# A change to a kernel

A Trainium2 kernel in raw Bass. Each change is traced through the code before it is run; then its result is given, and at the end why.

## The inputs

From the reference program:

~~~python
D_MODEL = 1024
BATCH = 1
SEQ = 256
DEPTH = 2
HEAD_DIM = 64
N_HEADS = D_MODEL // HEAD_DIM
N_HEADS_A = N_HEADS // 4
N_HEADS_B = N_HEADS // 4
N_HEADS_C = N_HEADS - N_HEADS_A - N_HEADS_B
WIDTH_A = N_HEADS_A * HEAD_DIM
WIDTH_B = N_HEADS_B * HEAD_DIM
WIDTH_C = N_HEADS_C * HEAD_DIM
DIFF_DIM = HEAD_DIM // 2
ROPE_THETA = 500000.0
ROPE_FRACTION = 4
Q_BLOCK = 128
MOBA_BLOCK = 256
MOBA_TOPK = 3
MOBA_Q_CHUNK = 32
DILATED_PATTERNS = ((128, 1), (512, 4), (2048, 16))
SW_BLOCK = 128
D_FF = ((8 * D_MODEL // 3 + 255) // 256) * 256
CONV_WIDTH = 3
EPS = 1e-6
NEG_INF = -1e30
DEPTH_2 = 1
SSM_WIDTH = D_MODEL // 2
SSM_GROUP = 16
SSM_GROUPS = SSM_WIDTH // SSM_GROUP
SSM_STATE = 64
DT_MIN = 1e-3
DT_MAX = 1e-1
ATTN_HEADS = 8
ATTN_KV_HEADS = 2
ATTN_WIDTH = ATTN_HEADS * HEAD_DIM
IDX_HEADS = 8
IDX_DIM = 32
TOPK_MAX = 256
ROPE_THETA_2 = 10000.0
NEG_BIG = -1e30
PEER_HEADS = 8
PEER_KEYS = 128
PEER_EXPERTS = PEER_KEYS * PEER_KEYS
PEER_KEY_DIM = 128
PEER_TOPK = 16
def setup_inputs(seed=0):
    out = dict(first_inputs(seed))
    for name, value in second_inputs(seed + 1).items():
        if name != "x":
            out[name + "_2"] = value
    return out
def setup_inputs(seed=0):
    import zlib
    import numpy as np
    out = dict(_drawn_inputs(seed))
    spreads = {}
    factors = {'a_re_2': 200.0,
     'norm_f_g_2': 22.961,
     'a_im_2': 32.4,
     'log_dt_2': 34.992,
     'b_re_2': 35.432,
     'b_im_2': 35.992,
     'c_re_2': 38.952,
     'c_im_2': 38.976}
    for name, (base, spread) in spreads.items():
        noise = np.random.default_rng([zlib.crc32(name.encode()), seed]).standard_normal(out[name].shape)
        drawn = base * np.exp(spread * noise) if base else spread * noise
        out[name] = __import__('jax').numpy.asarray(drawn.astype(out[name].dtype))
    for name, factor in factors.items():
        out[name] = (out[name] * factor).astype(out[name].dtype)
    return out
~~~

## The kernel

This version passes the check below. Parts that the changes do not touch are left out, as marked.

~~~python
import math
from contextlib import ExitStack
import numpy as np
import concourse.bass as bass
from concourse import mybir
F32 = mybir.dt.float32
F32R = mybir.dt.float32r
I32 = mybir.dt.int32
U32 = mybir.dt.uint32
BF16 = mybir.dt.bfloat16
ALU = mybir.AluOpType
ACTF = mybir.ActivationFunctionType
AX = mybir.AxisListType.X
EPS = 1e-6
NEG = -1e30
TAKEN = -3e38
MAGIC = 12582912.0
TWO_PI = 6.283185307179586
C1 = 6.28125
C2 = float(np.float32(TWO_PI - C1))
C3 = TWO_PI - C1 - C2
SIN_SCALE = 6.283185
DEPTH = 2
NTILE = 22
LAM_INIT = [0.8 - 0.6 * math.exp(-0.3 * layer) for layer in range(DEPTH)]
K_ID, K_IOTA, K_MC, K_MD, K_CA, K_SA, K_CI, K_SI, K_INV, K_T = 0, 128, 256, 768, 1280, 1344, 1408, 1440, 1472, 1484
K_W = K_T + 256
S_CONV = 0
S_LAM = S_CONV + 2 * 176
S_GD = S_LAM + 256
S_DSK = S_GD + 128
S_LDT = S_DSK + 4
S_ARE = S_LDT + 16
S_AIM = S_ARE + 16
S_W = S_AIM + 16
class Signal:
    def __init__(self, sem, name, step=1):
        self.sem, self.name, self.step, self.n, self.values = sem, name, step, 0, {}
    def up(self, *events):
        self.n += self.step
        for ev in events:
            self.values[ev] = self.n
        return self.sem
class Engine:
    def __init__(self, e, counting):
        self.e, self.counting, self.met = e, counting, {}
    def wait_ge(self, signal, *events):
        if not events:
            value = signal.n
        elif self.counting:
            value = 0
        else:
            value = max(signal.values[ev] for ev in events)
        if value > self.met.get(signal.name, 0):
            self.met[signal.name] = value
            self.e.wait_ge(signal.sem, value)
class Count:
    def then_inc(self, sem, n):
        return self
    def op(self, *args, **kwargs):
        return self
# ... lines 62 to 65 left out
def tcols(t):
    return slice(t * 128, (t + 1) * 128)
ALLC = slice(0, 256)
def program(nc, x_d, pos_d, consts_d, smalls_d, win_d, wout_d, wup_d, wdown_d, rows_d, wu_d, wqkv_d, wqk_d, wga_d, wsm_d,
            wglu_d, wsu_d, wau_d, wout2_d, wpq_d, keys_d, ut_d, vt_d, out_d, spill_d):
    with ExitStack() as ctx:
        def scoped(where, name, n, dt=F32):
            return where.enter_context(nc.sbuf_tensor(name, [128, n], dt))
# ... lines 74 to 105 left out
        BT = scoped(sc_2, "BT", 1024)[:, :].rearrange("p (j i s) -> p j i s", j=2, i=4)
# ... lines 107 to 117 left out
        banks = [ctx.enter_context(nc.psum_tensor(f"bank{i}", [128, 512], F32)) for i in range(8)]
        def signal(name, step=1):
            return Signal(ctx.enter_context(nc.semaphore(name)), name, step)
        pe_out, act_out, dve_out, pool_out = [signal(n) for n in ("pe_out", "act_out", "dve_out", "pool_out")]
# ... lines 122 to 127 left out
        plan, first = [], {}
        def stage(name, units):
            first[name] = len(plan)
            plan.extend(units)
        def quarters(w):
            return [(w[:, h * 1024:h * 1024 + 1024], 1024, True) for h in range(w.shape[1] // 1024)]
        for L in range(DEPTH):
            stage(("row", "n", L), [(rows_d[L], 1024, False)])
            stage(("win", L), sum([quarters(win_d[L, n]) for n in range(6)], []))
            stage(("wout", L), sum([quarters(wout_d[L, n]) for n in range(2)], []))
            stage(("row", "f", L), [(rows_d[2 + L], 1024, False)])
            stage(("wup", L), [(wup_d[L, f], 1024, True) for f in range(2 * NTILE)])
            stage(("wdown", L), [(wdown_d[L, f], 1024, True) for f in range(NTILE)])
        stage(("row", "g"), [(rows_d[4], 1024, False)])
        stage(("row", "n", 2), [(rows_d[5], 1024, False)])
        stage("wu", [(wu_d[n], 1024, True) for n in range(4)])
        stage("wqkv", quarters(wqkv_d[0]) + quarters(wqkv_d[1]))
        stage("wqk", [(wqk_d, 320, True)])
        stage("wga", sum([quarters(wga_d[n]) for n in range(4)], []))
        stage("wglu", [(wglu_d[n], 1024, True) for n in range(2)])
        stage("wsu", quarters(wsu_d[0]) + quarters(wsu_d[1]))
        stage("wau", quarters(wau_d[0]) + quarters(wau_d[1]))
        stage("wout2", quarters(wout2_d[0]) + quarters(wout2_d[1]))
        stage(("row", "f", 2), [(rows_d[6], 1024, False)])
        stage("wpq", [(wpq_d[n], 1024, True) for n in range(16)])
        stage("keys", [(keys_d[:, h * 1024:h * 1024 + 1024], 1024, False) for h in range(2)])
        n_early = len(plan)
        stage("ut", [(ut_d[n], 1024, True) for n in range(128)])
        stage("vt", [(vt_d[n], 1024, True) for n in range(128)])
        stage(("row", "o"), [(rows_d[7], 1024, False)])
        n_units = len(plan)
        slot = [i % 6 if i < n_early else (i - n_early) % 4 for i in range(n_units)]
        held, halves_of, before, halved = [], [], {}, {}
        for i in range(n_units):
            held.append(before.get(slot[i]))
            halves_of.append(halved.get(slot[i]))
            before[slot[i]] = i
            if plan[i][2]:
                halved[slot[i]] = i
        until, a = [], 0
        for i in range(n_units):
            while a < n_units and (held[a] is None or held[a] < i):
                a += 1
            until.append(a - 1)
        J_SEL = (29, 58)
        J_GATE, N_GR = 60, 64
        lower = []
        for i in range(n_units):
            d2 = first["wga"] - 8 <= i < first["wglu"] - 2
            if first["ut"] <= i < first["ut"] + J_GATE:
                lower.append("p")
            elif first["ut"] <= i < first["vt"]:
                lower.append("d")
            elif i >= first["ut"]:
                lower.append("dp"[i % 2])
            elif i >= first["wpq"]:
                lower.append("dp"[i % 2])
            elif i >= first["wglu"] - 2:
                lower.append("p")
            elif d2:
                lower.append("d")
            else:
                L = 0 if i < first["row", "n", 1] else 1
                if first["row", "n", L] + 7 <= i < first["wdown", L] - 5 and not (L == 0 and i < first["win", 0] + 6):
                    lower.append("ddp"[i % 3])
                elif first["wdown", L] <= i < first["wdown", L] + 14:
                    lower.append("p")
                elif first["wdown", L] + 14 <= i < first["wdown", L] + NTILE:
                    lower.append("d")
                else:
                    lower.append("dp"[i % 2])
        def raw_of(i):
            return raws[slot[i]][:, 0:plan[i][1]]
        def high_of(i):
            return whs[slot[i]][:, 0:plan[i][1]]
        def low_of(i):
            return wls[slot[i]][:, 0:plan[i][1]]
        def lo_out(i):
            return dve_lo if lower[i] == "d" else pool_lo
        def unit_pair(i, k, kt, cols):
            return [w.rearrange("p (k c) -> p k c", k=kt)[:, k, cols] for w in (high_of(i), low_of(i))]
        def used_by(i):
            return dve_out if plan[i][0] is not None and not plan[i][2] and not first["keys"] <= i < n_early else pe_out
        x = xs[:, :].rearrange("p (t d) -> p t d", t=2)
        hTh = hh[:, :].rearrange("p (k t) -> p k t", k=8)
        hTl = hl[:, :].rearrange("p (k t) -> p k t", k=8)
        cosT = tab_s[:, 0:4096].rearrange("p (n t) -> p n t", n=16)
        sinT = tab_s[:, 4096:8192].rearrange("p (n t) -> p n t", n=16)
        tab_half = [tab_s[:, :].rearrange("p (a n t) -> p a n t", a=2, n=16)[:, :, 8 * i:8 * i + 8, :] for i in range(2)]
        sta_at = [0]
        def stat(n):
            sta_at[0] += n
            assert sta_at[0] <= 760
            return sta[:, sta_at[0] - n:sta_at[0]]
        def con(c, n):
            return con_s[:, c - 128:c - 128 + n]
        def sml(c, n):
            return sml_s[:, c:c + n]
        def hT(k, cols):
            return hTh[:, k, cols], hTl[:, k, cols]
# ... lines 228 to 254 left out
        NB = 4
# ... lines 256 to 307 left out
        H = H_s[:, :].rearrange("p (j t) -> p j t", j=128)
        R_AT = 16800
        assert R_AT >= K_W - 128 + S_W + 8192 + 6144
        r_at = [R_AT]
        def RT(n):
            r_at[0] += n
            assert r_at[0] <= 32768
            return H_s[:, r_at[0] - n:r_at[0]]
        pqT = RT(4096).rearrange("p (n t) -> p n t", n=16)
        S = RT(4096).rearrange("p (t n c) -> p t n c", t=2, n=16)
# ... lines 318 to 324 left out
        gt = RT(128).rearrange("p (h k) -> p h k", h=8)
        zs = RT(8)
        sel = RT(256).rearrange("p (a n) -> p a n", a=2)
        cand = RT(2048).rearrange("p (h c) -> p h c", h=8)
        oh = RT(2048).rearrange("p (h k j) -> p h k j", h=8, k=16)
        selG, sel1, sel2 = [xs[:, 256 * j:256 * j + 256] for j in range(3)]
        oneh = [xs[:, 768 + 256 * j:1024 + 256 * j] for j in range(5)] + [oh_s[:, 256 * j:256 * j + 256] for j in range(4)]
        oneh = [a.rearrange("p (s n) -> p s n", s=2) for a in oneh]
        N_OH = len(oneh)
        def gate_bank(g):
            return (2, 3, 6, 7)[g % 4]
        def hid_bank(j):
            return (0, 1, 4, 5)[j % 4]
        def gated_before(j):
            return min(max(j - J_GATE, 0), N_GR)
        bank_of = {}
        def ps(*item):
            return banks[bank_of[item]][:, :]
        def quad(bank, n=4):
            return bank[:, 0:n * 128].rearrange("p (k c) -> p k c", k=n)
        down_order = [(f, t) for f in range(NTILE - 4) for t in range(2)]
        down_order += [(f, t) for t in range(2) for f in range(NTILE - 4, NTILE)]
        att_steps = [[] for _ in range(24)]
        c = 0
        for k in range(8, 24):
            for _ in range(1 + k % 2):
                att_steps[k].append(c)
                c += 1
        N_ATT = len(maps1)
        def sp(q):
            for i in range(n_units):
                j = held[i]
                if j is not None and plan[j][2]:
                    q.wait_ge(lo_out(j), ("lo", j))
                elif j is not None:
                    q.wait_ge(used_by(j), ("used", j))
                q.e.dma_start(raw_of(i), plan[i][0]).then_inc(slot_in[slot[i]].up(("raw", i)), 16)
            for t in range(2):
                q.wait_ge(dve_out, ("fin", t))
                q.e.dma_start(out_d[tcols(t), :], x[:, t, :]).then_inc(out_sent.up(("out", t)), 16)
            q.wait_ge(out_sent, ("out", 0), ("out", 1))
        def pe(p):
            emptied, also = [None] * 8, [None] * 8
            turn = [0]
            def rot(of=range(8)):
                turn[0] += 1
                return list(of)[turn[0] % len(of)]
            def claim(b):
                if emptied[b]:
                    p.wait_ge(emptied[b][0], *emptied[b][1:])
                if also[b]:
                    p.wait_ge(also[b][0], *also[b][1:])
                    also[b] = None
            def mm(out, pairs):
                for i, (l, r) in enumerate(pairs):
                    m = p.e.matmul(out, l, r, start=i == 0, stop=i == len(pairs) - 1)
                return m
            def mm3(out, lhs, rhs, start, stop, ready=None):
                n = len(lhs)
                for i in range(n):
                    if ready:
                        ready(i)
                    for j, (a, b) in enumerate(((0, 0), (0, 1), (1, 0))):
                        m = p.e.matmul(out, lhs[i][a], rhs[i][b], start=start and i == 0 and j == 0, stop=stop and i == n - 1 and j == 2)
                return m
            def unit(i):
                if plan[i][2]:
                    p.wait_ge(lo_out(i), ("lo", i))
                else:
                    p.wait_ge(slot_in[slot[i]], ("raw", i))
            def turned(st, src, ncol, ts, after, of=range(8)):
                for t in ts:
                    for q in range(ncol // 4):
                        b = rot(of)
                        claim(b)
                        p.wait_ge(*after(t))
                        for k in range(4):
                            m = p.e.transpose(banks[b][:, k * 128:k * 128 + 128], src[:, t, (4 * q + k) * 128:(4 * q + k + 1) * 128], ids[:, :])
                        m.then_inc(pe_out.up(("T", st, t, q)), 1)
                        bank_of["T", st, t, q] = b
                        emptied[b] = (dve_out, ("hT", st, t, q))
            def by_tokens(tag, u0, n_slabs, cw, nu, kper, off, ready, empties, of=range(8), skew=(), between=None):
                for n in range(n_slabs):
                    bs = [rot(of), rot(of)]
                    order = [(h, t) for h in range(nu) for t in range(2)]
                    if n in skew:
                        order.sort(key=lambda ht: ht[1])
                    for h, t in order:
                        i, b = u0 + n * nu + h, bs[t]
                        if t == 0:
                            unit(i)
                        elif n in skew and h == 0 and between:
                            between()
                        if h == 0:
                            claim(b)
# ... lines 420 to 422 left out
                        if h == nu - 1:
                            bank_of[tag, n, t] = b
                            emptied[b] = empties(n, t)
                            m.then_inc(pe_out.up(("mm", tag, n, t), ("used", i) if t else None), 1)
                        elif t:
# ... lines 428 to 430 left out
            def by_features(tag, u0, n_slabs, kt, c2, off, ready, empties):
                for n in range(n_slabs):
                    i = u0 + n
                    unit(i)
                    for c in range(c2):
                        b = rot()
                        claim(b)
                        m = mm3(banks[b][:, 0:256], [unit_pair(i, k, kt, tcols(c)) for k in range(kt)],
                                [hT(off + k, ALLC) for k in range(kt)], True, True, ready)
                        bank_of[tag, c2 * n + c] = b
                        emptied[b] = empties(c2 * n + c)
                        m.then_inc(pe_out.up(("mm", tag, c2 * n + c), ("used", i) if c == c2 - 1 else None), 1)
            def run(gen):
                for _ in gen:
                    pass
            def ready_tokens(st):
                return lambda t, k: p.wait_ge(dve_out, ("hT", st, t, k // 4))
            def ready_both(st):
                return lambda k: p.wait_ge(dve_out, ("hT", st, 0, k // 4), ("hT", st, 1, k // 4))
            def scores(tag, maps, i, ready):
                nk, qT, kT = maps[i][0:3]
                b = i % 2
                claim(b)
                ready(i)
                mm(banks[b][:, 0:128 * nk], [(qT, kT)]).then_inc(pe_out.up(("sc", tag, i)), 1)
                emptied[b] = (dve_out, ("msk", tag, i))
            def weights_turned(tag, maps, buf, i):
                b = 2 + i % 2
                claim(b)
                p.wait_ge(act_out, ("ex", tag, i))
                for k in range(maps[i][0]):
                    m = p.e.transpose(banks[b][:, 128 * k:128 * k + 128], buf[:, 1024 + 256 * (i % NB) + 128 * k:1152 + 256 * (i % NB) + 128 * k], ids[:, :])
                m.then_inc(pe_out.up(("eT", tag, i)), 1)
                emptied[b] = (act_out if i % 2 else dve_out, ("eTc", tag, i))
            def weighted(tag, maps, buf, i):
                nk, v, ob, oc = maps[i][0], maps[i][3], maps[i][6], maps[i][7]
                p.wait_ge(act_out if i % 2 else dve_out, ("eTc", tag, i))
                if oc == 0:
                    claim(ob)
                mm(banks[ob][:, oc:oc + 64], [(buf[:, 2048 + 256 * (i % NB) + 128 * k:2176 + 256 * (i % NB) + 128 * k], v[k]) for k in range(nk)]
                   ).then_inc(pe_out.up(("pv", tag, i)), 1)
            p.wait_ge(id_in, "id")
            turned(("n", 0), mix, 8, (0, 1), lambda t: (dve_out, ("nrm", ("n", 0), t)))
            for L in range(DEPTH):
                def qk_ready(i):
                    p.wait_ge(dve_out, *[("qkT", L, j) for j in {"A": (0, ), "B": (4, ), "C": (8, 12)}[maps1[i][8]]])
                    p.wait_ge(act_out, *[("qkT", L, j) for j in {"A": (2, ), "B": (6, ), "C": (10, 14)}[maps1[i][8]]])
                    n = {"A": 1, "B": 2, "C": 5}[maps1[i][8]]
                    p.wait_ge(dve_out, ("ev", "win", L, n, 0))
                    p.wait_ge(act_out, ("ev", "win", L, n, 1))
                def qk_turned(js, roped):
                    for j in js:
                        b = rot((0, 1))
                        claim(b)
                        p.wait_ge(*roped)
                        for s in range(2):
                            for t in range(2):
                                m = p.e.transpose(banks[b][:, s * 256 + t * 128:s * 256 + t * 128 + 128], qkv[:, t, qk_cols[j + s]:qk_cols[j + s] + 128], ids[:, :])
                        m.then_inc(pe_out.up(("qkT", L, j)), 1)
                        bank_of["qkT", L, j] = b
                        emptied[b] = (act_out if j // 2 % 2 else dve_out, ("qkT", L, j))
                def att_step(c):
                    if c < N_ATT:
# ... lines 494 to 498 left out
                    for i, tag in ((15, "A"), (23, "B"), (31, "C"), (39, "C")):
                        if c - 4 == i:
                            emptied[maps1[i][6]] = (dve_out, ("mix", L, tag, maps1[i][0] - 1, "ps"))
                    if c - 4 == 7:
                        emptied[maps1[7][6]] = (dve_out, ("mix", L, "A", 0, "ps"))
                    if c - 4 == 35:
                        turned(("m", L), mix, 8, (0,), lambda t: (dve_out, ("mix", L, "C", 0, "ps")), of=(0, 1))
# ... lines 506 to 509 left out
                for k in range(24):
                    next(slabs)
                    if k == 7:
                        qk_turned((0, 2), (dve_out, ("rope", L, 0)))
# ... lines 514 to 526 left out
                for f in range(NTILE):
# ... lines 528 to 535 left out
                    bank_of["up", L, f] = b
                    emptied[b] = (dve_out, ("conv", L, f, 1))
                acc = [[rot() for _ in range(2)] for _ in range(2)]
                for f, t in down_order:
# ... lines 540 to 542 left out
                    for n in range(2):
# ... lines 544 to 549 left out
                        if f == NTILE - 1:
                            bank_of["down", L, t, n] = b
                            emptied[b] = (dve_out, ("xd", L, t, n))
                            m.then_inc(pe_out.up(("down", L, t, n), ("used", i) if t and n else None), 1)
                        elif t and n:
# ... lines 555 to 559 left out
            for j in range(2):
# ... lines 561 to 566 left out
                bank_of["BT", j] = b
                emptied[b] = (act_out if j else dve_out, ("BT", j))
            low, high = (0, 1, 2, 3), (4, 5, 6, 7)
            def projections():
                yield from by_tokens("wqkv", first["wqkv"], 2, 512, 4, 2, 0, ready_tokens(("n", 2)), lambda n, t: (act_out, ("ev", "wqkv", n, t)), of=low)
                yield from by_tokens("wqk", first["wqk"], 1, 40, 1, 8, 0, ready_tokens(("n", 2)), lambda n, t: (act_out, ("ev", "wqk", n, t)), of=low)
                yield from by_tokens("wga", first["wga"], 4, 512, 4, 2, 0, ready_tokens(("n", 2)), lambda n, t: (act_out, ("ev", "wga", n, t)), of=low)
            fill = projections()
            def state_in(n):
                b = 4 + n % 2
                claim(b)
                o = 32 * (n % 4)
                p.wait_ge(dve_out, ("BT", 0), ("ev", "u", 2))
                p.wait_ge(act_out, ("BT", 1), ("ev", "u", 3))
                for j in range(2):
                    m = mm(banks[b][:, 256 * j:256 * j + 256], [(BT[o:o + 32, j, n // 4, :], uT[o:o + 32, n // 4, :])])
                m.then_inc(pe_out.up(("bu", n)), 1)
                bank_of["bu", n] = b
                emptied[b] = (dve_out, ("prod", n))
            def state_out(n):
                yb = 6 + n // 4 % 2
                o = 32 * (n % 4)
                if n % 4 == 0:
                    claim(yb)
                p.wait_ge(dve_out, "nCi")
                p.wait_ge(pool_out, ("state", n))
                for j, l in enumerate((Cr, nCi)):
                    m = p.e.matmul(banks[yb][o:o + 32, 0:256], l[:, 32 * n:32 * n + 32], states[n % 2][:, j, :], start=j == 0, stop=j == 1, tile_position=(0, o))
                m.then_inc(pe_out.up(("ys", n)), 1)
                bank_of["ys", n // 4] = yb
                emptied[yb] = (dve_out, ("gy", n // 4))
            state_in(0)
            for n in range(16):
                if n + 1 < 16:
                    state_in(n + 1)
                if n:
                    state_out(n - 1)
                next(fill)
            state_out(15)
            for _ in range(4):
                next(fill)
            for j in (8, 6, 0, 2, 4):
                b = rot(high)
# ... lines 610 to 616 left out
                bank_of["qT2", j] = b
                emptied[b] = (act_out, ("qT2", j))
            def chosen(t):
                for h in range(8):
                    b = rot(high)
                    claim(b)
                    o = 32 * (h % 4)
                    p.wait_ge(act_out, ("qT2", 6))
                    mm(banks[b][:, 0:128 * t + 128], [(qT2[o:o + 32, 6 + h // 4, tcols(t)], qT2[o:o + 32, 8, 0:128 * t + 128])]
                       ).then_inc(pe_out.up(("idx", t, h)), 1)
                    bank_of["idx", t, h] = b
                    emptied[b] = (act_out, ("rel", t, h))
            chosen(0)
            run(fill)
# ... lines 631 to 633 left out
            def sel_ready(i):
                p.wait_ge(act_out, ("qT2", 4))
# ... lines 636 to 642 left out
            for t in range(2):
                emptied[4 + t] = (dve_out, ("ya", t))
            turned("ya", ya, 4, (0, 1), lambda t: (dve_out, ("ya", t)))
            run(by_tokens("wau", first["wau"], 2, 512, 2, 2, 0, ready_tokens("ya"), lambda n, t: (dve_out, ("ga", n, t))))
            turned("me", gates, 8, (0, 1), lambda t: (dve_out, ("me", 1, 1)))
            run(by_tokens("wout2", first["wout2"], 2, 512, 4, 2, 0, ready_tokens("me"), lambda n, t: (dve_out, ("xa", 2, t, n)), skew=(0, 1)))
            turned(("f", 2), gates[:, :, 1024:2048], 8, (0, 1), lambda t: (dve_out, ("nrm", ("f", 2), t)))
            by_features("pq", first["wpq"], 16, 8, 1, 0, ready_both(("f", 2)), lambda c: (act_out if c % 2 else dve_out, ("ev", "pq", c)))
            u = first["keys"]
            for t in range(2):
                for n in range(0, 16, 4):
                    b = rot()
                    claim(b)
                    p.wait_ge(dve_out, ("ev", "pq", n + 2))
                    p.wait_ge(act_out, ("ev", "pq", n + 3))
                    unit(u + n // 8)
                    for j in range(4):
                        m = mm(banks[b][:, j * 128:(j + 1) * 128],
                               [(pqT[:, n + j, tcols(t)], raw_of(u + n // 8)[:, (n + j) % 8 * 128:(n + j) % 8 * 128 + 128])])
                    m.then_inc(pe_out.up(("S", t, n), *([("used", u), ("used", u + 1)] if t and n == 12 else [])), 1)
                    bank_of["S", t, n] = b
                    emptied[b] = (act_out if n // 4 % 2 else dve_out, ("S", t, n))
            def hidden(j):
                i, b = first["ut"] + j, hid_bank(j)
                unit(i)
                claim(b)
                m = mm3(banks[b][:, 0:256], [unit_pair(i, k, 8, tcols(0)) for k in range(8)], [hT(k, ALLC) for k in range(8)], True, True, ready_both(("f", 2)))
                m.then_inc(pe_out.up(("used", i), ("hid", j)), 1)
                emptied[b] = (dve_out, ("HG", j)) if gated_before(j) else (act_out, ("H", j))
            def sel_turned(t):
                b = 2 + t
                claim(b)
                p.wait_ge(dve_out, ("picked", t))
                for j, src in enumerate((gt.rearrange("p h k -> p (h k)"), sel[:, 0, :], sel[:, 1, :])):
                    m = p.e.transpose(banks[b][:, j * 128:(j + 1) * 128], src, ids[:, :])
                m.then_inc(pe_out.up(("sel", t)), 1)
                emptied[b] = (dve_out, ("selG", t))
            def gates_of(g):
                b = gate_bank(g)
                claim(b)
                for t in range(4):
                    k = 4 * g + t
                    p.wait_ge(dve_out, ("oh", k))
                    o = oneh[k % N_OH]
                    mm(banks[b][:, t * 128:(t + 1) * 128], [(o[:, 0, :], o[:, 1, :])]
                       ).then_inc(pe_out.up(("Gt", k), ("G", g) if t == 3 else None), 1)
                emptied[b], also[b] = (dve_out, ("G", g)), (act_out, ("Gs", g))
            def down(js):
                for t in range(2):
                    for j in js:
                        i = first["vt"] + j
                        if t == 0:
                            unit(i)
                            p.wait_ge(dve_out, ("acl", j))
                        for n in range(2):
                            b = 4 + 2 * t + n
                            if j == 0:
                                claim(b)
                            m = mm3(banks[b][:, :], [(ach[j % 2][:, tcols(t)], acl[j % 2][:, tcols(t)])], [unit_pair(i, 0, 1, slice(n * 512, (n + 1) * 512))],
                                    j == 0, j == 127)
                            if t and n:
                                m.then_inc(pe_out.up(("used", i), ("V", j), ("Vend", t) if j == 127 else None), 1)
                            elif n and j == 127:
                                m.then_inc(pe_out.up(("Vend", t)), 1)
            for j in range(128):
                if j in J_SEL:
                    sel_turned(J_SEL.index(j))
                hidden(j)
                if 0 <= j - J_GATE < N_GR:
                    gates_of(j - J_GATE)
            for j in range(126):
                down([j])
            down([126, 127])
        def act(a):
            for out, src, sig, ev in ((x, x_d, x_in, "x"), (pos_i, pos_d, pos_in, "pos"), (ids[:, :], consts_d[:, 0:128], id_in, "id"),
                                      (con_s[:, :], consts_d[:, 128:K_W], con_in, "con"), (sml(0, S_W), smalls_d, sml_in, "sml")):
                a.e.dma_start(out, src).then_inc(sig.up(ev), 16)
            at = [0]
            def stream(i):
                while at[0] <= until[i]:
                    u = at[0]
                    at[0] += 1
                    if plan[u][2]:
                        a.wait_ge(slot_in[slot[u]], ("raw", u))
                        if halves_of[u] is not None:
                            a.wait_ge(pe_out, ("used", halves_of[u]))
                        a.e.activation(high_of(u), raw_of(u), ACTF.Copy).then_inc(act_hi.up(("hi", u)), 1)
            def do(out, src, f, ev, **kw):
                a.e.activation(out, src, f, **kw).then_inc(act_out.up(ev), 1)
            def squares(st, t, buf, *after):
                a.wait_ge(*after)
                do(buf[:, t, :], x[:, t, :], ACTF.Square, ("sq", st, t), accum_out=ss[:, t:t + 1])
            def turned(st, ts, nq, k_off=0):
                for t in ts:
                    for q in range(nq):
                        a.wait_ge(pe_out, ("T", st, t, q))
                        do(hTh[:, k_off + 4 * q:k_off + 4 * q + 4, tcols(t)], quad(ps("T", st, t, q)), ACTF.Copy, ("hTh", st, t, q))
            def exps(tag, maps, buf, i):
                nk, scale = maps[i][0], maps[i][5]
                a.wait_ge(dve_out, ("msk", tag, i))
                if i >= NB:
                    a.wait_ge(pe_out, ("eT", tag, i - NB))
                do(buf[:, 1024 + 256 * (i % NB):1024 + 256 * (i % NB) + 128 * nk], buf[:, 256 * (i % NB):256 * (i % NB) + 128 * nk], ACTF.Exp, ("ex", tag, i),
                   bias=mx[:, i:i + 1], scale=-1.0, accum_out=den[:, i:i + 1])
            def weights_copied(tag, maps, buf, i):
                nk = maps[i][0]
                if i % 2:
                    a.wait_ge(pe_out, ("eT", tag, i))
                    do(buf[:, 2048 + 256 * (i % NB):2048 + 256 * (i % NB) + 128 * nk], banks[2 + i % 2][:, 0:128 * nk], ACTF.Copy, ("eTc", tag, i))
# ... lines 752 to 806 left out
                def y_high(f):
                    a.wait_ge(pool_out, ("ym", L, f))
                    do(yTh[:, f, :], cb[f % 4][0], ACTF.Copy, ("yh", L, f))
# ... lines 810 to 873 left out
            for n in range(16):
                next(fill)
            a.wait_ge(dve_out, ("gy", 3))
            do(gy, gy, ACTF.Gelu_apprx_tanh, "gelu")
            for _ in range(4):
                next(fill)
            for j in (8, 6, 0, 2, 4):
                ns = min(2, 9 - j)
                a.wait_ge(pe_out, ("qT2", j))
                do(qT2[:, j:j + ns, :], ps("qT2", j)[:, 0:256 * ns].rearrange("p (s t) -> p s t", s=ns), ACTF.Copy, ("qT2", j))
            def chosen(t):
                for h in range(8):
                    a.wait_ge(pe_out, ("idx", t, h))
                    if 8 * t + h >= 4:
                        a.wait_ge(dve_out, ("rel", *divmod(8 * t + h - 4, 8)))
                    do(rel[h % 4][:, 0:128 * t + 128], ps("idx", t, h)[:, 0:128 * t + 128], ACTF.Relu, ("rel", t, h))
# ... lines 890 to 932 left out
                    do(S[:, t, n:n + 4, :], quad(ps("S", t, n)), ACTF.Copy, ("S", t, n))
            stream(first["keys"])
            stream(first["keys"] + 1)
            for j in range(128):
                if j in J_SEL:
                    t = J_SEL.index(j)
                    a.wait_ge(dve_out, ("top", t))
                    do(gt, gt, ACTF.Exp, ("gt", t))
                stream(first["ut"] + j)
                n, b = 4 * gated_before(j), hid_bank(j)
                a.wait_ge(pe_out, ("hid", j))
# ... lines 944 to 947 left out
                if n:
                    do(banks[b][:, 0:n], banks[b][:, 0:n], ACTF.Gelu_apprx_tanh, ("H", j))
                g = j - J_GATE
                if 0 <= g < N_GR:
                    a.wait_ge(pe_out, ("G", g))
                    do(H[:, j + 1:128, 4 * g:4 * g + 4], banks[gate_bank(g)][:, :].rearrange("p (t j) -> p j t", t=4)[:, j + 1:128, :],
                       ACTF.Copy, ("Gs", g))
            def split_gated(j):
                a.wait_ge(dve_out, ("G", N_GR - 1), ("HG", 127))
                if j >= 2:
                    a.wait_ge(pe_out, ("V", j - 2))
                do(ach[j % 2], H[:, j, :], ACTF.Copy, ("ach", j))
# ... lines 960 to 967 left out
            a.wait_ge(spilled, "spill")
            a.wait_ge(dve_out, ("G", N_GR - 1))
            a.e.dma_start(xs[:, :], spill_d).then_inc(back_in.up("back"), 16)
            for t in range(2):
                a.wait_ge(dve_out, ("xo", t))
                do(H_s[:, 1024 * t:1024 * t + 1024], x[:, t, :], ACTF.Square, ("sq", "o", t), accum_out=ss[:, t:t + 1])
        def dve(v):
            at = [0]
            def stream(i):
                while at[0] <= until[i]:
                    u = at[0]
                    at[0] += 1
                    if plan[u][2] and lower[u] == "d":
                        v.wait_ge(act_hi, ("hi", u))
                        v.e.tensor_tensor(low_of(u), raw_of(u), high_of(u).bitcast(F32), ALU.subtract).then_inc(dve_lo.up(("lo", u)), 1)
            def tt(out, a, b, op, ev=None, alone=False):
                if not alone:
                    v.wait_ge(dve_out)
                v.e.tensor_tensor(out, a, b, op).then_inc(dve_out.up(ev), 1)
            def ts(out, a, s1, s2, op0, op1, ev=None):
                v.wait_ge(dve_out)
                if op1 is None:
                    v.e.tensor_scalar(out, a, s1, None, op0).then_inc(dve_out.up(ev), 1)
                else:
                    v.e.tensor_scalar(out, a, s1, s2, op0, op1).then_inc(dve_out.up(ev), 1)
            def stt(out, a, s, b, op0, op1, ev=None):
                v.wait_ge(dve_out)
                v.e.scalar_tensor_tensor(out, a, s, b, op0, op1).then_inc(dve_out.up(ev), 1)
            def copy(out, a, ev=None, alone=False):
                if not alone:
                    v.wait_ge(dve_out)
                v.e.tensor_copy(out, a).then_inc(dve_out.up(ev), 1)
            def reciprocal(out, a):
                v.wait_ge(dve_out)
                v.e.reciprocal(out, a).then_inc(dve_out.up(), 1)
            def reduce_sum(out, a):
                v.wait_ge(dve_out)
                v.e.tensor_reduce(out, a, AX, ALU.add).then_inc(dve_out.up(), 1)
            def norm_scale(st, t, buf, row):
                v.wait_ge(act_out, ("sq", st, t))
                ts(ms[:, t:t + 1], ss[:, t:t + 1], 1.0 / 1024, EPS, ALU.mult, ALU.add, ("ms", st, t))
                v.wait_ge(pool_out, ("rs", st, t))
                v.wait_ge(slot_in[slot[row]], ("raw", row))
                v.wait_ge(dve_out)
                v.e.scalar_tensor_tensor(buf[:, t, :], x[:, t, :], rstd[:, t:t + 1], raw_of(row), ALU.mult, ALU.mult
                                         ).then_inc(dve_out.up(("nrm", st, t), ("used", row) if t else None), 1)
            def halves_low(k0, n, cols, src, hi, ev):
                v.wait_ge(act_out, hi)
                tt(hTl[:, k0:k0 + n, cols], src, hTh[:, k0:k0 + n, cols].bitcast(F32), ALU.subtract, ev, alone=True)
            def turned(st, ts_, nq, k_off=0):
                for t in ts_:
                    for q in range(nq):
                        halves_low(k_off + 4 * q, 4, tcols(t), quad(ps("T", st, t, q)), ("hTh", st, t, q), ("hT", st, t, q))
            def reduced(out, src, tmp, quarter, ev):
                ts(tmp, src, 1.0 / TWO_PI, quarter, ALU.mult, ALU.add)
                ts(tmp, tmp, MAGIC, None, ALU.add, None)
                ts(tmp, tmp, MAGIC, None, ALU.subtract, None)
                cur = src
                for c in (C1, C2, C3):
                    stt(out, tmp, -c, cur, ALU.mult, ALU.add)
                    cur = out
                if quarter:
                    ts(out, out, math.pi / 2, None, ALU.add, None)
                ts(out, out, 3.1415925, -3.1415925, ALU.min, ALU.max, ev)
# ... lines 1032 to 1125 left out
            def masked(tag, maps, buf, i):
                nk, mask, scale, b = maps[i][0], maps[i][4], maps[i][5], i % 2
                v.wait_ge(pe_out, ("sc", tag, i))
                if i >= NB:
                    v.wait_ge(act_out, ("ex", tag, i - NB))
                v.e.tensor_tensor_reduce(buf[:, 256 * (i % NB):256 * (i % NB) + 128 * nk], banks[b][:, 0:128 * nk], mask, -scale, 3e38, ALU.add, ALU.min,
                                         mx[:, i:i + 1]).then_inc(dve_out.up(("msk", tag, i)), 1)
            def weights_copied(tag, maps, buf, i):
                nk = maps[i][0]
                if i % 2 == 0:
                    v.wait_ge(pe_out, ("eT", tag, i))
                    copy(buf[:, 2048 + 256 * (i % NB):2048 + 256 * (i % NB) + 128 * nk], banks[2 + i % 2][:, 0:128 * nk], ("eTc", tag, i), alone=True)
            def add_to_x(n, t, bank, ev):
                tt(x[:, t, n * 512:(n + 1) * 512], x[:, t, n * 512:(n + 1) * 512], bank[:, :], ALU.add, ev, alone=True)
# ... lines 1140 to 1145 left out
            for L in range(DEPTH):
# ... lines 1147 to 1167 left out
                def normalised(i, n, t, c, tag, col, last):
                    r = rden[:, i:i + n]
                    v.wait_ge(act_out, ("ex", ("a", L), last))
                    reciprocal(r, den[:, i:i + n])
                    v.wait_ge(pe_out, ("pv", ("a", L), last))
                    tt(mix[:, t, col:col + 64 * n].rearrange("p (h d) -> p h d", h=n),
                       banks[outs[tag][t]][:, c:c + 64 * n].rearrange("p (h d) -> p h d", h=n),
                       r.unsqueeze(2).broadcast_to([128, n, 64]), ALU.mult, ("mix", L, tag, t, "ps"))
                later = []
                def att_step(c):
# ... lines 1178 to 1184 left out
                    for g in later:
                        next(g, None)
                    if i == 35:
                        turned(("m", L), (0,), 2)
# ... lines 1189 to 1193 left out
                for k in range(24):
# ... lines 1195 to 1201 left out
                    stream(first["win", L] + k)
                    next(constants_, None)
                    if k == 3:
                        v.wait_ge(act_out, "cosP", ("ev", "win", L, 0, 1))
# ... lines 1206 to 1281 left out
            def projections(n):
                for _ in range(n):
                    stream(fill[0])
                    fill[0] += 1
            def skipped(n):
                i = n // 4
                v.wait_ge(pe_out, ("ys", n))
                stt(gy[:, i, :], uT[:, i, :], dsk[:, i:i + 1], ps("ys", i)[:, 0:256], ALU.mult, ALU.add, ("gy", i))
# ... lines 1290 to 1353 left out
            def gated(tag, which):
                for n in range(2):
                    for h in range(2):
                        if h == 1:
                            for t in range(2):
                                sl = gates[:, t, which * 1024 + n * 512:which * 1024 + (n + 1) * 512]
                                v.wait_ge(pe_out, ("mm", tag, n, t))
                                tt(sl, ps(tag, n, t)[:, :], sl, ALU.mult, ("ga" if which else "gs", n, t))
                                if which:
                                    s0 = gates[:, t, n * 512:(n + 1) * 512]
                                    tt(s0, s0, sl, ALU.add, ("me", n, t))
                        stream(first[tag] + 2 * n + h)
# ... lines 1366 to 1401 left out
                    copy(S[:, t, n:n + 4, :], quad(ps("S", t, n)), ("S", t, n), alone=True)
            stream(first["keys"])
            stream(first["keys"] + 1)
            def top16(values, index, s_, ev=None):
                v.wait_ge(dve_out)
                v.e.max(values[:, 0:8], s_).then_inc(dve_out.up(), 1)
                v.wait_ge(dve_out)
                v.e.max_index(index[:, 0:8], values[:, 0:8], s_).then_inc(dve_out.up(), 1)
                v.wait_ge(dve_out)
                v.e.match_replace(s_, values[:, 0:8], s_, TAKEN).then_inc(dve_out.up(), 1)
                v.wait_ge(dve_out)
                v.e.max(values[:, 8:16], s_).then_inc(dve_out.up(), 1)
                v.wait_ge(dve_out)
                v.e.max_index(index[:, 8:16], values[:, 8:16], s_).then_inc(dve_out.up(), 1)
            def routing(t):
                v.wait_ge(act_out, ("S", t, 12))
                for n in range(16):
                    top16(v16[:, n, :], i16[:, n, :], S[:, t, n, :])
                    yield
                vv = v16.rearrange("p (h c) k -> p h c k", c=2)
                tt(cand.rearrange("p h (i j) -> p h i j", i=16), vv[:, :, 0, :].unsqueeze(3).broadcast_to([128, 8, 16, 16]),
                   vv[:, :, 1, :].unsqueeze(2).broadcast_to([128, 8, 16, 16]), ALU.add)
                for h in range(8):
                    top16(tops[:, h, :], pos[:, h, :], cand[:, h, :])
                    yield
                tt(gt, tops, tops[:, :, 0:1].broadcast_to([128, 8, 16]), ALU.subtract, ("top", t))
                posf_ = pos.rearrange("p h k -> p (h k)")
                ts(pau, posf_, 4, None, ALU.logical_shift_right, None)
                ts(pbu, posf_, 15, None, ALU.bitwise_and, None)
                copy(pa, pau)
                copy(pb, pbu)
                copy(if16, i16)
                yield
                ifv = if16.rearrange("p (h c) k -> p h c k", c=2)
                for c, pp in ((0, pa), (1, pb)):
                    tt(oh, pp.rearrange("p (h k) -> p h k", h=8).unsqueeze(3).broadcast_to([128, 8, 16, 16]),
                       iot.unsqueeze(1).unsqueeze(1).broadcast_to([128, 8, 16, 16]), ALU.is_equal)
                    yield
                    tt(oh, oh, ifv[:, :, c, :].unsqueeze(2).broadcast_to([128, 8, 16, 16]), ALU.mult)
                    reduce_sum(sel[:, c, :].rearrange("p (h k) -> p h k", h=8), oh)
                    yield
                v.wait_ge(act_out, ("gt", t))
                reduce_sum(zs, gt)
                reciprocal(zs, zs)
                tt(gt, gt, zs.unsqueeze(2).broadcast_to([128, 8, 16]), ALU.mult, ("picked", t))
            def sel_turned(t):
                bank = banks[2 + t]
                v.wait_ge(pe_out, ("sel", t))
                v.wait_ge(spilled, "spill")
                copy(sel1[:, tcols(t)], bank[:, 128:256])
                copy(sel2[:, tcols(t)], bank[:, 256:384])
                copy(selG[:, tcols(t)], bank[:, 0:128], ("selG", t))
            def one_hots(g):
                for k in range(4 * g, 4 * g + 4):
                    o = oneh[k % N_OH]
                    v.wait_ge(dve_out, ("selG", 1))
                    if k >= N_OH:
                        v.wait_ge(pe_out, ("Gt", k - N_OH))
                    v.e.tensor_scalar(o[:, 0, :], iob, sel1[:, k:k + 1], None, ALU.is_equal).then_inc(dve_out.up(), 1)
                    v.e.tensor_scalar(o[:, 1, :], iob, sel2[:, k:k + 1], selG[:, k:k + 1], ALU.is_equal, ALU.mult).then_inc(dve_out.up(("oh", k)), 1)
            def gates_in(g):
                n = J_GATE + g + 1
                hv = H[:, 0:n, 4 * g:4 * g + 4]
                v.wait_ge(pe_out, ("G", g))
                v.wait_ge(act_out, ("H", J_GATE + g))
                tt(hv, hv, banks[gate_bank(g)][:, :].rearrange("p (t j) -> p j t", t=4)[:, 0:n, :], ALU.mult, ("G", g), alone=True)
            def gated_hidden(j):
                n = 4 * gated_before(j)
                if n:
                    v.wait_ge(act_out, ("H", j))
                    tt(H[:, j, 0:n], H[:, j, 0:n], banks[hid_bank(j)][:, 0:n], ALU.mult, ("HG", j), alone=True)
            steps = routing(0)
            for j in range(128):
                if j in J_SEL:
                    for _ in steps:
                        pass
                    sel_turned(J_SEL.index(j))
                    steps = routing(1) if j == J_SEL[0] else iter(())
                next(steps, None)
                stream(first["ut"] + j)
                g = j - J_GATE
                if 0 < g <= N_GR:
                    gates_in(g - 1)
                gated_hidden(j - 1)
                if 0 <= g < N_GR:
                    one_hots(g)
            gated_hidden(127)
            def split_gated(j):
                v.wait_ge(act_out, ("ach", j))
                tt(acl[j % 2], H[:, j, :], ach[j % 2].bitcast(F32), ALU.subtract, ("acl", j), alone=True)
            split_gated(0)
            for j in range(128):
                if j + 1 < 128:
                    split_gated(j + 1)
                if j < 126:
                    stream(first["vt"] + j)
            stream(first["vt"] + 126)
            stream(first["vt"] + 127)
            for t in range(2):
                v.wait_ge(pe_out, ("Vend", t))
                v.wait_ge(back_in, "back")
                for n in range(2):
                    tt(x[:, t, n * 512:(n + 1) * 512], x[:, t, n * 512:(n + 1) * 512], banks[4 + 2 * t + n][:, :], ALU.add, ("xo", t))
                v.wait_ge(act_out, ("sq", "o", t))
                ts(ms[:, t:t + 1], ss[:, t:t + 1], 1.0 / 1024, EPS, ALU.mult, ALU.add, ("ms", "o", t))
                v.wait_ge(pool_out, ("rs", "o", t))
                v.wait_ge(slot_in[slot[first["row", "o"]]], ("raw", first["row", "o"]))
                stt(x[:, t, :], x[:, t, :], rstd[:, t:t + 1], raw_of(first["row", "o"]), ALU.mult, ALU.mult, ("fin", t))
        def pool(g):
            at = [0]
            def stream(i):
                while at[0] <= until[i]:
                    u = at[0]
                    at[0] += 1
                    if plan[u][2] and lower[u] == "p":
                        g.wait_ge(act_hi, ("hi", u))
                        g.e.tensor_tensor(low_of(u), raw_of(u), high_of(u).bitcast(F32), ALU.subtract).then_inc(pool_lo.up(("lo", u)), 1)
            def tt(out, a, b, op, ev=None, alone=False):
                if not alone:
                    g.wait_ge(pool_out)
                g.e.tensor_tensor(out, a, b, op).then_inc(pool_out.up(ev), 1)
            def root(st, t):
                g.wait_ge(dve_out, ("ms", st, t))
                tt(rstd[:, t:t + 1], ms[:, t:t + 1], neghalf[:, 0:1], ALU.pow, ("rs", st, t))
            def rope(u, half, cos, sin, tmp, ev):
                n = 2 * u.shape[2] * half
                per = tmp[0].shape[1] // n
                ts4 = [tmp[i // per][:, i % per * n:(i % per + 1) * n].rearrange("p (t u f) -> p t u f", t=2, u=u.shape[2]) for i in range(4)]
# ... lines 1530 to 1544 left out
                def att_step(c):
                    if c - 4 in (10, 18):
                        t = (c - 14) // 8
                        g.wait_ge(dve_out, ("ms", "A", L, t))
                        tt(rlam[t], rlam[t], neghalf[:, 0:4], ALU.pow, ("rs", "A", L, t))
# ... lines 1550 to 1565 left out
                def y_low(f):
                    g.wait_ge(act_out, ("yh", L, f))
                    tt(yTl[:, f, :], cb[f % 4][0], yTh[:, f, :].bitcast(F32), ALU.subtract, ("y", L, f))
# ... lines 1569 to 1591 left out
            def projections(n):
                for _ in range(n):
                    stream(fill[0])
                    fill[0] += 1
# ... lines 1596 to 1627 left out
            for j in range(128):
                stream(first["ut"] + j)
            for j in range(126):
                stream(first["vt"] + j)
# ... lines 1632 to 1635 left out
        for engine in (pe, sp, act, dve, pool):
# ... lines 1637 to 1641 left out
        def _(e):
            sp(Engine(e, False))
        @block.scalar
        def _(e):
            act(Engine(e, False))
        @block.vector
        def _(e):
            dve(Engine(e, False))
        @block.tensor
        def _(e):
            pe(Engine(e, False))
        @block.gpsimd
        def _(e):
            pool(Engine(e, False))
# ... lines 1656 to 1679 left out
def slabs(w, width):
    d, n = w.shape
    return w.reshape(d // 128, 128, n // width, width).transpose(2, 1, 0, 3).reshape(n // width, 128, -1)
def feat(v):
    return v.reshape(-1, 128).T
def layout(i):
# ... lines 1686 to 1732 left out
    u = np.asarray(i["peer_u_2"])[0].reshape(128, 128, 8, 128)
    a["ut"] = u.transpose(1, 3, 2, 0).reshape(128, 128, 1024)
    v = np.asarray(i["peer_v_2"])[0].reshape(128, 128, 1024)
    a["vt"] = v.transpose(1, 0, 2)
    return a
_ORDER = ["x", "pos", "consts", "smalls", "win", "wout", "wup", "wdown", "rows", "wu", "wqkv", "wqk", "wga", "wsm", "wglu", "wsu",
          "wau", "wout2", "wpq", "keys", "ut", "vt"]
def kernel(**inputs):
    import concourse.bacc as _bacc
# ... lines 1742 to 1745 left out
    for name in _ORDER:
        a = np.ascontiguousarray(made[name])
        arrays[f"in_{name}_dram"] = a
        args.append(nc.dram_tensor(f"in_{name}_dram", a.shape, mybir.dt.from_np(a.dtype), kind="ExternalInput").ap())
    out = nc.dram_tensor("out_0_dram", (256, 1024), F32, kind="ExternalOutput").ap()
    spill = nc.dram_tensor("spill_dram", (128, 2048), F32, kind="Internal").ap()
# ... lines 1752 to 1755 left out
~~~

## The check

Each version is built for the chip and then run in the instruction-level simulator with its race detector on. The run must end, and the outputs must be finite and agree with the reference within bounds. A version can fail by a data race, a semaphore race, a deadlock, NaN or inf, wrong values, a read of memory that it has not written, or a refusal by the build. The simulator fills memory that was never written with NaN and refuses most reads of bytes that still belong to an earlier tile.

## Change 1, to the kernel above

~~~diff
--- before.py
+++ after.py
@@ -169,8 +169,8 @@
             while a < n_units and (held[a] is None or held[a] < i):
                 a += 1
             until.append(a - 1)
-        J_SEL = (29, 58)
-        J_GATE, N_GR = 60, 64
+        J_SEL = (25, 51)
+        J_GATE, N_GR = 53, 64
         lower = []
         for i in range(n_units):
             d2 = first["wga"] - 8 <= i < first["wglu"] - 2
@@ -364,7 +364,7 @@
                 q.e.dma_start(out_d[tcols(t), :], x[:, t, :]).then_inc(out_sent.up(("out", t)), 16)
             q.wait_ge(out_sent, ("out", 0), ("out", 1))
         def pe(p):
-            emptied, also = [None] * 8, [None] * 8
+            emptied = [None] * 8
             turn = [0]
             def rot(of=range(8)):
                 turn[0] += 1
@@ -372,9 +372,6 @@
             def claim(b):
                 if emptied[b]:
                     p.wait_ge(emptied[b][0], *emptied[b][1:])
-                if also[b]:
-                    p.wait_ge(also[b][0], *also[b][1:])
-                    also[b] = None
             def mm(out, pairs):
                 for i, (l, r) in enumerate(pairs):
                     m = p.e.matmul(out, l, r, start=i == 0, stop=i == len(pairs) - 1)
@@ -686,7 +683,7 @@
                     o = oneh[k % N_OH]
                     mm(banks[b][:, t * 128:(t + 1) * 128], [(o[:, 0, :], o[:, 1, :])]
                        ).then_inc(pe_out.up(("Gt", k), ("G", g) if t == 3 else None), 1)
-                emptied[b], also[b] = (dve_out, ("G", g)), (act_out, ("Gs", g))
+                emptied[b] = (dve_out, ("G", g))
             def down(js):
                 for t in range(2):
                     for j in js:
@@ -1463,7 +1460,7 @@
                 n = J_GATE + g + 1
                 hv = H[:, 0:n, 4 * g:4 * g + 4]
                 v.wait_ge(pe_out, ("G", g))
-                v.wait_ge(act_out, ("H", J_GATE + g))
+                v.wait_ge(act_out, ("Gs", g))
                 tt(hv, hv, banks[gate_bank(g)][:, :].rearrange("p (t j) -> p j t", t=4)[:, 0:n, :], ALU.mult, ("G", g), alone=True)
             def gated_hidden(j):
                 n = 4 * gated_before(j)
@@ -1478,13 +1475,16 @@
                     sel_turned(J_SEL.index(j))
                     steps = routing(1) if j == J_SEL[0] else iter(())
                 next(steps, None)
-                stream(first["ut"] + j)
+                if j % 5 == 4:
+                    next(steps, None)
                 g = j - J_GATE
+                if 0 <= g < N_GR:
+                    one_hots(g)
+                stream(first["ut"] + j - (g >= 0))
                 if 0 < g <= N_GR:
                     gates_in(g - 1)
                 gated_hidden(j - 1)
-                if 0 <= g < N_GR:
-                    one_hots(g)
+            stream(first["ut"] + 127)
             gated_hidden(127)
             def split_gated(j):
                 v.wait_ge(act_out, ("ach", j))
~~~

### Trace

1. Hunks in order.
 - a: `J_SEL` goes from (29, 58) to (25, 51) and `J_GATE` from 60 to 53. This moves the "p"/"d" split of the `ut` halves, the transposes of the selection, the gating groups and `gated_before`.
 - b, c: `also` leaves `pe` and `claim`. This touches gate banks 2, 3, 6, 7.
 - d: `gates_of` now records only `(dve_out, ("G", g))`.
 - e: `gates_in` waits for act `("Gs", g)` instead of `("H", J_GATE + g)`.
 - f: the DVE loop gets an extra `next(steps, None)` when `j % 5 == 4`. `one_hots(g)` moves ahead of `stream`, the stream index drops by one once `g >= 0`, and `stream(first["ut"] + 127)` follows the loop.

2. Range of the new constants. The gate groups run at j = 53..116, and `gates_in` runs for g-1 = 0..63 at j = 54..117. 117 is below 128, so all 64 groups are emitted, and `("G", 63)`, awaited by `split_gated` and by the reload of `xs`, exists. `gated_before(j)` reaches 64 at j = 117, so n = 256 for 117..127. Before the change it was 256 for 124..127, so an empty ungated slice was already met. The line that writes the ungated part is among those left out; the range adds no new kind of value.

3. Do the gating columns cover each element exactly once? `Gs` of g writes `H[:, j + 1:128, 4 * g:4 * g + 4]` with j = 53+g, and `gates_in(g)` multiplies rows 0..53+g. For row 54 only group 0 precedes it: n = 4, and `gated_hidden(54)` multiplies columns 0:4. Groups 1..63 multiply row 54's columns 4:256 directly. Row 53 has n = 0 and is covered by all groups. Row 127 has n = 256. The cover is complete and disjoint.

4. Removed wait: can PE rewrite a gate bank before ACT has copied it? `claim` for group g+4 waits dve `("G", g)`. That DVE multiply now follows `v.wait_ge(act_out, ("Gs", g))`, so the ACT copy has finished first. The chain PE ← DVE ← ACT replaces the direct wait. For `down`, banks 6 and 7 carry the G events of groups 62 and 63, with the same chain. The two readers of one bank are also now ordered, which suits the Trainium skill's PSUM rule that two engines must not access one bank and quadrant at once.

5. Does dropping the wait for `("H", J_GATE + g)` expose rows 0..53+g? In `act`, iteration j issues the H activation before the `Gs` copy, both counting on `act_out`. The ScalarE queue is strict FIFO as the Trainium skill states it, and the `Gs` value is higher than every H value up to j. Reaching it means all earlier increments have arrived, so the older wait is implied.

6. Routing pace. `routing` yields 16 + 8 + 1 + 4 = 29 times. For t = 0, iterations 0..23 call `next` 24 + 4 = 28 times. At j = 24 the plain call is the 29th and the extra call is the 30th, which runs the tail: `v.wait_ge(act_out, ("gt", 0))`. ACT issues that Exp at j = 25, so DVE in iteration 24 waits for ACT in iteration 25. Question: is this a cycle?

7. ACT reaches 25 after H(24). That needs PE `hid` 24: its low half comes from Pool ("p" below 53), and bank 0 is released by act H(20), since `gated_before` is 0. Raw loads wait for Pool's low halves. `("top", 0)` was incremented on DVE before the wait. PE's iteration 25 waits for `picked`, but the Exp precedes ACT's next use of PE. No printed link returns to DVE's iteration 24, so the wait is met.

8. For t = 1, iterations 25..48 call 24 + 4 = 28 times, and j = 49 brings the 29th and 30th, which waits for `("gt", 1)`, issued by ACT at j = 51. ACT must finish iterations 49 and 50. `stream` at 50 converts up to unit 53, whose raw load needs lo(49) from Pool and whose half needs `used` 49. PE's hidden(50) needs lo(50) from Pool. The first low half owed by DVE is unit 53, used at hidden(53), beyond this point. It closes without a cycle.

9. Buffer reuse across the two routings: `gt` and `sel` are rewritten by routing(1) only after DVE's `sel_turned(0)`, which waits `("sel", 0)`, PE's completed transposes. The group copies onto rows 54..127, overlying the routing buffers, start after `("G", 0)`. PE issues that after `sel_turned(1)`, itself after `picked` 1, and PE matmuls complete in program order. The overlay is safe.

10. Stream shift. In `ut`, `held[a] = a - 4` gives `until[ut + i]` = i+3. At j = 53 the call with 52 adds nothing beyond 55; at j = 54 it reaches 56. In general DVE has produced lo up to j+1 before iteration j, and hidden(j) needs lo(j). At j = 127 the call with 126 reaches vt+1, and the added final call reaches vt+2. No unit is skipped.

11. Middle trip, j = 80, g = 27. `one_hots(27)` writes k = 108..111 and waits up to Gt 102, in group 25, which PE computes in its iteration 78. Stream reaches unit 82, whose hi came in ACT's iteration 79 and whose raw load needs lo(78), made earlier. `gates_in(26)` needs Gs 26, ACT's iteration 79, needing G 26 from one-hots made at DVE iteration 79 and bank 6 released by G 22. `gated_hidden(79)` needs H(79). PE's hidden(80) needs HG(76), issued at DVE iteration 77. All dependencies point backwards.

12. Moved one-hots: `iob` is read only; `sel1`, `sel2` and `selG` are complete by the wait on `("selG", 1)`. Each reused buffer waits for Gt k-9, so neither reader nor writer overlaps. Last trip, k = 255, waits Gt 246, group 61. This also holds.

13. Hand-over of low halves: DVE writes lo(53) into the slot used by Pool's lo(49). It waits hi(53), and ACT waited `("used", 49)` before that, so PE's read is over. Counts on `dve_lo` and `pool_lo` come from `lower` in both passes.

14. Weighing. The riskiest new dependence is DVE at j = 49 waiting for ACT's Exp at j = 51; the "p" assignment below `J_GATE` closes it. The riskiest new access is the gate bank rewritten without `also`, closed by the `Gs` wait in `gates_in`. The ACT lines around the H write are left out and carry the remaining doubt. The forecast is a pass.

Verdict before the run: it passes the check (chance of passing: 90 in 100).

### Result

The version passed the check. It also gave the right result on a Trainium2 chip.

## Why change 1 passed

A near version failed with a data race:

~~~text
PsumBankConflict: PSUM bank conflict (core 0): DVE READ(bank2) and the earlier Activation READ(bank2) both use PSUM bank 2, partitions 0-31, and nothing orders them: the earlier instruction is Activation instruction #849 and engine DVE is only synchronized with Activation instructions through #848.
Prior Instruction I-2885 : ACT Activation wait:S[pe_out]>=761 out=[dt.float32@H_set+13824:[[32768, 128], [256, 74], [1, 4]]] in=[dt.float32@bank2_set+54:[[512, 128], [1, 74], [128, 4]], 0, 1, 0] func=ActivationFunctionType.Copy  update:S[act_out]++1
[cut]
~~~

From that version to this one:

~~~diff
--- before.py
+++ after.py
@@ -365,5 +365,5 @@
             q.wait_ge(out_sent, ("out", 0), ("out", 1))
         def pe(p):
-            emptied, also = [None] * 8, [None] * 8
+            emptied = [None] * 8
             turn = [0]
             def rot(of=range(8)):
@@ -373,7 +373,4 @@
                 if emptied[b]:
                     p.wait_ge(emptied[b][0], *emptied[b][1:])
-                if also[b]:
-                    p.wait_ge(also[b][0], *also[b][1:])
-                    also[b] = None
             def mm(out, pairs):
                 for i, (l, r) in enumerate(pairs):
@@ -687,5 +684,5 @@
                     mm(banks[b][:, t * 128:(t + 1) * 128], [(o[:, 0, :], o[:, 1, :])]
                        ).then_inc(pe_out.up(("Gt", k), ("G", g) if t == 3 else None), 1)
-                emptied[b], also[b] = (dve_out, ("G", g)), (act_out, ("Gs", g))
+                emptied[b] = (dve_out, ("G", g))
             def down(js):
                 for t in range(2):
@@ -1464,5 +1461,5 @@
                 hv = H[:, 0:n, 4 * g:4 * g + 4]
                 v.wait_ge(pe_out, ("G", g))
-                v.wait_ge(act_out, ("H", J_GATE + g))
+                v.wait_ge(act_out, ("Gs", g))
                 tt(hv, hv, banks[gate_bank(g)][:, :].rearrange("p (t j) -> p j t", t=4)[:, 0:n, :], ALU.mult, ("G", g), alone=True)
             def gated_hidden(j):
~~~

The likeliest place to break is the gate bank, read by two engines. ACT copies part of it under `("Gs", g)`; DVE multiplies the rest in `gates_in(g)`. `v.wait_ge(act_out, ("Gs", g))` orders the two reads. As PE's `claim` waits for DVE's `("G", g)`, the same line also lets `also` go.

The near version waited for `("H", J_GATE + g)`, the ACT instruction before that copy. Its message fits group 0: 74 rows, 128 - 54, starting at element 13824 = 54 × 256, columns 0 to 3, from bank 2. DVE was synchronized through #848; the copy is #849. The DVE read is likely `gates_in(0)`.

The kernel before the change had that weak wait too. There `stream(first["ut"] + j)` preceded `gates_in(g - 1)` and waited for the high half of unit j + 3, which ACT issues in iteration j, after `Gs` of g - 1. With `- (g >= 0)` the stream waits only for unit j + 2, issued in ACT's previous iteration before that copy, so the incidental order is gone.

The deciding rule is in the Trainium skill and in the message: two engines must not access one PSUM bank and quadrant unordered, reads included. Dropping `also` without the `Gs` wait: not run.

The trace in hindsight. The forecast was right. Step 4 decided it: "The two readers of one bank are also now ordered". Recounted: 29 yields; the 30th call falls at j = 24 and j = 49; the streams reach units 55, 56, 82, vt+1 and vt+2; Gt 102 and 246 lie in groups 25 and 61.

Step 10 tested the stream shift for missing halves only; it did not note that the shift removes the old order between `Gs` and `gates_in`. Step 2 left the ungated-part line open, and step 12's "`iob` is read only" rests on partly left-out code. The pass settles these doubts, and the early waits for `gt` in steps 6 to 8, for this version.

To carry over. When a wait-carrying call such as `stream` is moved or shifted, list which other accesses its wait happened to order; two engines reading one PSUM bank and quadrant need an order that covers the other reader itself, and a wait on the instruction before it does not give that.
